# A change to a kernel

A Trainium2 kernel in raw Bass. Each change is traced through the code before it is run; then its result is given, and at the end why.

## The inputs

From the reference program:

~~~python
D_MODEL = 1024
BATCH = 1
SEQ = 512
DEPTH = 2
DEC_BATCH = 8
DEC_SEQ = 1
PAST_LEN = 4096
PAGE_SIZE = 128
N_A_LAYERS = DEPTH // 2
N_B_LAYERS = DEPTH - N_A_LAYERS
N_DENSE = (DEPTH + 1) // 2
N_MOE = DEPTH // 2
DN_HEADS = 6
DN_DK = 128
DN_DV = 128
DN_QK_DIM = DN_HEADS * DN_DK
DN_V_DIM = DN_HEADS * DN_DV
CONV_W = 4
CONV_DIM = 2 * DN_QK_DIM + DN_V_DIM
CHUNK = 64
MLA_HEADS = 6
Q_LORA = 384
KV_LORA = 256
QK_NOPE = 128
QK_ROPE = 64
V_HEAD = 128
ROPE_THETA = 10000.0
Q_BLOCK = 128
MLA_SCALE = (QK_NOPE + QK_ROPE) ** -0.5
N_MEM = 256
MEM_HEADS = 4
MEM_HD = 64
MEM_DIM = MEM_HEADS * MEM_HD
MIX_WIDTH = DN_V_DIM + MEM_DIM
IN_A = CONV_DIM + DN_V_DIM + 2 * DN_HEADS + MEM_DIM
IN_B = Q_LORA + MEM_DIM
D_FF = 2816
N_EXPERTS = 8
TOP_K = 2
D_FF_E = 1408
EPS = 1e-6
kernel_name = "yoco_gdn_mla_memory_decoder_step"
F32 = jnp.float32
~~~

The reference program's inputs, by name, type and shape:

~~~text
x_prompt: float32 [1, 512, 1024]
x_sample: float32 [8, 1, 1024]
cache_mem_k: float32 [2, 8, 256, 4, 64]
cache_mem_v: float32 [2, 8, 256, 4, 64]
cache_ckv: float32 [320, 128, 256]
cache_kpe: float32 [320, 128, 64]
state_delta: float32 [1, 8, 6, 128, 128]
state_conv: float32 [1, 8, 3, 2304]
page_table: int32 [8, 32]
mem_prompt: float32 [1, 256, 1024]
g_mix: float32 [2, 1024]
g_ffn: float32 [2, 1024]
g_final: float32 [1024]
w_in_a: float32 [1, 1024, 3340]
conv_w: float32 [1, 4, 2304]
a_log: float32 [1, 6]
dt_bias: float32 [1, 6]
g_onorm: float32 [1, 128]
w_in_b: float32 [1, 1024, 640]
g_qlora: float32 [1, 384]
w_q_b: float32 [1, 384, 1152]
g_kv: float32 [1024]
w_kv_a: float32 [1024, 320]
g_ckv: float32 [256]
w_uk: float32 [256, 6, 128]
w_uv: float32 [256, 6, 128]
g_mem: float32 [2, 1024]
w_mem_kv: float32 [2, 1024, 512]
w_out: float32 [2, 1024, 1024]
w_gate: float32 [1, 1024, 2816]
w_up: float32 [1, 1024, 2816]
w_down: float32 [1, 2816, 1024]
w_router: float32 [1, 1024, 8]
we_gate: float32 [1, 8, 1024, 1408]
we_up: float32 [1, 8, 1024, 1408]
we_down: float32 [1, 8, 1408, 1024]
~~~

## The kernel

This version passes the check below. Parts that the changes do not touch are left out, as marked.

~~~python
from contextlib import ExitStack
# ... lines 2 to 7 stand in the diff
ACT = mybir.ActivationFunctionType
X = mybir.AxisListType.X
P = 128
D = 1024
KT = D // P
S = 512
NB = 8
T = S + NB
# ... lines 16 to 21 left out
QKV = 3 * H
CONV = QKV * HD
IN_A = CONV + H * HD + 2 * H + 256
MEM = 256
# ... lines 26 to 31 left out
QHP = KV + ROPE
FE = 1408
FB = FE // P
DENSE_PARTS = 2
NE = 8
PAGES = 32
GP = 8
NG = PAGES // GP
PAIRS = NB * PAGES // 2
SP_PAIRS = PAGES // 2
# ... lines 42 to 47 stand in the diff
MEM_SCALE = MD ** -0.5
WS = 11
DS = 4
UW = 3 + S + NB * CW
# ... lines 52 to 57 left out
SLOTS = 176
ROWS = SLOTS // 2
PASSES = (2 * T + NE * (SLOTS - 1)) // SLOTS
ZROWS = -(-(PASSES + 1) * SLOTS // P)
ZFILL = 4
ZCOLS = 256
NGAIN = 8
NEG = -1e30
def build(nc, a, o):
    (y_prompt, y_sample, p_delta, p_conv, p_ckv, p_kpe, p_mem_k, p_mem_v, s_delta, s_conv, s_ckv, s_kpe) = o
# ... lines 68 to 85 stand in the diff
        convw = sb("convw", [P, QKV, 28])
        cnew = sb("cnew", [P, QKV, 11])
        g_on = sb("g_on", [P, 1])
        g_ql = sb("g_ql", [P, 3])
        g_ck = sb("g_ck", [P, 2])
        page_rows = sb("page_rows", [P, NB * NG], I32)
        page_f = sb("page_f", [P, NB * NG])
# ... lines 93 to 101 left out
        vnt = sb("vnt", [P, P])
        small = sb("small", [P, 1150])
        taken = [0]
        def bit(*shape):
            n = 1
            for k in shape:
                n *= k
            v = small[:, taken[0]:taken[0] + n]
            taken[0] += n
            if len(shape) == 2:
                v = v.rearrange("p (a b) -> p a b", a=shape[0])
            if len(shape) == 3:
                v = v.rearrange("p (a b c) -> p a b c", a=shape[0], b=shape[1])
            return v
# ... lines 116 to 129 left out
        olat, otmp = bit(2, NB * H), bit(2, H)
        lg, lgm, lgs, chosen = bit(5, NE), bit(5), bit(5), bit(5, NE)
        eq, oh, oh2, tv = bit(5, NE), bit(5, NE), bit(5, NE), bit(5)
        top1, top2 = bit(5), bit(5)
        atmax, atsum = bit(H, NT), bit(H, NT)
        assert taken[0] <= shared, taken
        taken[0] = 0
# ... lines 137 to 149 stand in the diff
                n *= s
            assert at % 4 == 0 and at + 4 * n <= arena_bytes, (at, shape)
            v = arena[:, at // 4:at // 4 + n]
            if len(shape) == 2:
                v = v.rearrange("p (a b) -> p a b", a=shape[0])
            if len(shape) == 3:
                v = v.rearrange("p (a b c) -> p a b c", a=shape[0], b=shape[1])
            return v, at + 4 * n
# ... lines 158 to 177 left out
        cout, _ = place(q, 2, 512)
        EG, q = place(q, S)
        DT, q = place(q, S)
        t1, _ = place(q, S)
# ... lines 182 to 184 left out
        lmw, q = place(q, 2 * LEVELS * P // 4)
        lmask = lmw.bitcast(U8).rearrange("p (l j) -> p l j", l=2 * LEVELS)
        sqb, q = place(gdn0, 2, T)
        nrb, q = place(q, 2, T)
# ... lines 189 to 207 stand in the diff
        kpeT, q = place(q, T)
        qn, q = place(q, H, T)
        qp, q = place(q, 3, T)
        wuk, q = place(q, 2, H * P)
# ... lines 212 to 229 left out
        more_slots, _ = place(after_mq1, PSLOTS - 1 - NG, GP * QHP)
        ckT, _ = place(q, AHEAD + 1, 4 * P)
        wkT, _ = place(q, H, 2 * P)
# ... lines 233 to 245 left out
        bank = [ctx.enter_context(nc.psum_tensor(f"bank{i}", [P, 512], F32))[:, :] for i in range(8)]
        bank_full = [sem(f"bank_full{i}") for i in range(8)]
        bank_free = [sem(f"bank_free{i}") for i in range(8)]
        w_loaded = [sem(f"w_loaded{i}") for i in range(WS)]
        w_used = [sem(f"w_used{i}") for i in range(WS)]
        d_loaded = [sem(f"d_loaded{i}") for i in range(DS)]
        d_used = [sem(f"d_used{i}") for i in range(DS)]
# ... lines 253 to 263 left out
        zeros = sem("zeros")
# ... lines 265 to 307 left out
        pool_step = sem("pool_step")
# ... lines 309 to 321 left out
        slot_ready = sem("slot_ready")
        table_ready = sem("table_ready")
        rows_out = sem("rows_out")
# ... lines 325 to 330 stand in the diff
        normed = sem("normed")
        rooted = sem("rooted")
        out_sq = sem("out_sq")
# ... lines 334 to 359 left out
        loops = {}
        def claim(pe, key, signal=None, pinned=None):
# ... lines 362 to 365 left out
            if n:
                pe.wait_ge(bank_free[b], n)
# ... lines 368 to 376 left out
        def filled(eng, key):
            b, _, s, v = result[key]
            eng.wait_ge(s, v)
# ... lines 380 to 382 left out
        def freed(eng, key):
            b, n, _, _ = result[key]
            eng.wait_ge(bank_free[b], n + 1)
        def weights_block(pe, key, rhs, spans):
# ... lines 387 to 391 left out
            pe.wait_ge(w_loaded[s], 16 * (n + 1))
            out = [claim(pe, (key, i), (w_used[s], n + 1)) for i in range(len(spans))]
            for kt in range(KT):
                for i, (lo, hi) in enumerate(spans):
# ... lines 396 to 401 stand in the diff
            def norm_sum(i, nth, ktiles=KT, src=None):
                src = hT if src is None else src
                pe.wait_ge(sq_done, nth)
# ... lines 405 to 430 left out
            for kt in range(KT):
# ... lines 432 to 434 left out
                mm.then_inc(full(("xT", kt)), 1)
# ... lines 436 to 673 left out
            def channel_mixer(name, parts):
                f0, w0, d0 = loops[name] = (list(uses), list(w_uses), [2 * loops["parts"]] * DS)
                assert w_turn[0] % WS == 0
                per = [8] * 4 + [7] * 4
# ... lines 678 to 849 left out
            for k in range(PAIRS + SP_PAIRS + LAG):
                if k + AHEAD < PAIRS:
                    turn_pair(k + AHEAD)
                before, at = k // SP_PAIRS - 1, k % SP_PAIRS
# ... lines 854 to 857 left out
                if 0 <= before < NB and at == 3:
                    pe.wait_ge(pdiag_ready, before + 1)
                    b = claim(pe, ("pmB", before))
                    pe.matmul(b[:, 0:H], ones[0:H, :], pdiag[0:H, :], start=True, stop=True).then_inc(full(("pmB", before)), 1)
                v = k - SP_PAIRS - LAG
                if 0 <= v:
                    sample, vpair = divmod(v, SP_PAIRS)
                    vG, vj = divmod(v, GP // 2)
                    values, _ = page_slot(vG)
# ... lines 867 to 876 left out
                if k < PAIRS:
                    n, pair = divmod(k, SP_PAIRS)
# ... lines 879 to 894 left out
                if v >= 0:
                    n, pair = sample, vpair
                    if pair == 1:
                        pe.wait_ge(psum_ready, n + 1)
                        b = claim(pe, ("ptot", n))
                        pe.matmul(b[:, 0:H], ones, psums, start=True, stop=True).then_inc(full(("ptot", n)), 1)
# ... lines 901 to 925 left out
            for name, src in (("ht", hT), ("xt", xT)):
# ... lines 927 to 933 left out
                if name == "ht":
                    pe.wait_ge(chosen_ready, 1)
                    b = claim(pe, "upto")
                    for t in range(NT + 2):
                        for u in range(min(t + 1, NT + 1)):
                            n = P if u < NT else NB
                            mm = pe.matmul(b[:, t * NE:(t + 1) * NE], (incl if u == t else ones)[0:n, :], chosen[0:n, u, :],
                                           start=(u == 0), stop=(u == min(t, NT)))
                    mm.then_inc(full("upto"), 1)
            def expert_tokens(g, b):
                for j in range(2):
                    for r in range(2):
# ... lines 946 to 951 stand in the diff
            pe.wait_ge(bank_free[6], uses[6])
            pe.wait_ge(bank_free[7], uses[7])
            while w_turn[0] % WS:
                w_turn[0] += 1
# ... lines 956 to 980 stand in the diff
                        pe.wait_ge(bank_free[bk], p * per[bk] + f0[bk] + 2 + i // 2)
                        for r in range(2):
# ... lines 983 to 996 stand in the diff
        @block.vector
        def _(dve):
            steps = [0]
            def link(ins):
                steps[0] += 1
                ins.then_inc(dve_step, 1)
                dve.wait_ge(dve_step, steps[0])
# ... lines 1004 to 1032 left out
            for kt in range(KT):
                b = filled(dve, ("xT", kt))
                dve.tensor_copy(xT[:, kt, 0:S], b).then_inc(free(("xT", kt)), 1)
            b = filled(dve, "xTs")
            dve.tensor_copy(xT[:, :, S:T], b[:, 0:KT * NB].rearrange("p (k n) -> p k n", k=KT)).then_inc(free("xTs"), 1)
# ... lines 1038 to 1040 left out
            def gate_inputs():
                b = filled(dve, "ba")
                dve.wait_ge(zeros, 3)
# ... lines 1044 to 1156 left out
                            dve.tensor_copy(St[:, i, :], b[:, 0:P]).then_inc(free(("ds", h, c)), 1)
# ... lines 1158 to 1235 left out
            def channel_mixer(name, parts):
                f0, w0, d0 = loops[name]
                per = [8] * 4 + [7] * 4
# ... lines 1239 to 1340 left out
            for k in range(PAIRS + SP_PAIRS + LAG + 4):
                if k + AHEAD < PAIRS:
                    turned(k + AHEAD)
                n, at = k // SP_PAIRS - 1, k % SP_PAIRS
                if 0 <= n < NB:
                    mine = own[:, n * H:(n + 1) * H]
                    exn, tot, Pp = exn2[:, n % 2, :], tot2[:, n % 2, :], Pp2[:, n % 2, :]
                    if at == 0:
                        b = filled(dve, ("sc", n))
                        dve.tensor_reduce(pmax, b[:, 0:PAGES * H].rearrange("p (g h) -> p h g", h=H), X, ALU.max).then_inc(pmax_ready, 1)
                    if at == 1:
                        bt = filled(dve, ("pmT", n))
                        dve.tensor_reduce(pmx[0:H, :], bt[0:H, 0:P], X, ALU.max).then_inc(free(("pmT", n)), 1)
                        freed(dve, ("pmT", n))
                        dve.tensor_scalar(pdiag[0:H, :], ident[0:H, 0:H], pmx[0:H, :], None, ALU.mult).then_inc(pdiag_ready, 1)
                    if at == 3:
# ... lines 1357 to 1363 left out
                        dve.tensor_tensor(Pp.rearrange("p (g h) -> p g h", h=H), pages, mxb.unsqueeze(1).to_broadcast([P, PAGES, H]),
                                          ALU.subtract).then_inc(free(("sc", n)), 1)
                    if at == 5:
# ... lines 1367 to 1369 left out
                        dve.tensor_reduce(psums, Pp.rearrange("p (g h) -> p h g", h=H), X, ALU.add).then_inc(psum_ready, 1)
                    if at == LAG + 2:
                        bt = filled(dve, ("ptot", n))
                        dve.tensor_tensor(tot, bt[:, 0:H], exn, ALU.add).then_inc(free(("ptot", n)), 1)
# ... lines 1374 to 1389 left out
            dve.tensor_copy(hT[:, 0:H, S:T], b[:, 0:H * NB].rearrange("p (h n) -> p h n", h=H)).then_inc(free("ov"), 1)
# ... lines 1391 to 1396 left out
            def over(v):
# ... lines 1398 to 1401 left out
            dve.tensor_copy(lg[0:NB, NT, :], b[0:NB, NT * NE:(NT + 1) * NE]).then_inc(free("rt"), 1)
            freed(dve, "rt")
            link(dve.tensor_reduce(lgm, lg, X, ALU.max))
            dve.tensor_tensor(lg, lg, over(lgm), ALU.subtract).then_inc(lg_ready, 1)
# ... lines 1406 to 1417 left out
            dve.tensor_tensor(chosen, oh, oh2, ALU.add).then_inc(chosen_ready, 1)
# ... lines 1419 to 1432 left out
            link(dve.tensor_tensor(upto2[:, 4:], upto1[:, 4:], upto1[:, 0:NE], ALU.add))
            link(dve.tensor_scalar(first, upto2[:, 3:3 + NE], float(SLOTS), -1.0, ALU.mult, ALU.add))
            dve.tensor_tensor(place_of, b[:, 0:5 * NE].rearrange("p (a b) -> p a b", a=5),
                              first.unsqueeze(1).to_broadcast([P, 5, NE]), ALU.add).then_inc(free("upto"), 1)
            freed(dve, "upto")
            for j, hot in enumerate((oh, oh2)):
# ... lines 1439 to 1466 stand in the diff
                n = P if t < NT else NB
                y1, y2 = back[0:n, 2 * t, :], back[0:n, 2 * t + 1, :]
                link(dve.scalar_tensor_tensor(out=y1, in0=y1, scalar=top1[0:n, t:t + 1], in1=xtok2[0:n, t, :],
                                              op0=ALU.mult, op1=ALU.add))
                dve.scalar_tensor_tensor(out=y1, in0=y2, scalar=top2[0:n, t:t + 1], in1=y1,
                                         op0=ALU.mult, op1=ALU.add).then_inc(summed, 1)
# ... lines 1473 to 1480 left out
        def _(act):
            steps = [0]
            def link(ins):
                steps[0] += 1
                ins.then_inc(act_step, 1)
                act.wait_ge(act_step, steps[0])
            def copy(key, dst, src=None, func=ACT.Copy, scale=1.0):
                b = filled(act, key)
                act.activation(dst, b[:, 0:dst.free_size()] if src is None else src(b), func, scale=scale).then_inc(free(key), 1)
            def squares(ready):
                for kt in range(KT):
                    ready(kt)
                    act.activation(hT[:, kt, :], xT[:, kt, :], ACT.Square).then_inc(sq_done, 1)
# ... lines 1494 to 1502 left out
            act.wait_ge(zeros, 3)
# ... lines 1504 to 1506 left out
            for l in range(2):
                for blk in range(4):
                    copy((("kv", l, blk), 0), memkT[:, l, blk, :] if blk < 2 else kvT[:, l, blk, :])
                for t in range(2):
                    b = filled(act, ("mtok", l, t))
                    act.activation(mkt[:, l, t, :], b[:, 0:MEM], ACT.Copy)
                    act.activation(memv[:, l, t, :], b[:, MEM:2 * MEM], ACT.Copy).then_inc(free(("mtok", l, t)), 1)
            rms(NORM_MIX0, D)
            def silu(blk):
                act.wait_ge(conv_y, CW * (blk + 1))
                y = Y[:, blk % 2, :]
                act.activation(qkv[:, blk, 0:S], y[:, 0:S], ACT.Silu).then_inc(qkv_ready, 1)
                act.activation(qkv[:, blk, S:T], y[:, S + 3::CW], ACT.Silu).then_inc(qkv_ready, 1)
            for blk in range(QKV + H + 2):
                keys = [(("a", blk), hf) for hf in range(2)]
                if blk < QKV:
# ... lines 1523 to 1529 left out
                    act.activation(u[:, S + 6:UW:CW], b[:, S - HALF:HALF], ACT.Copy).then_inc(free(keys[1]), 1)
# ... lines 1531 to 1536 left out
                if blk == 0:
# ... lines 1538 to 1540 left out
                    act.activation(E1, E1, ACT.Ln, bias=ones[:, 0:1]).then_inc(gate_ex, 1)
# ... lines 1542 to 1651 left out
            def channel_mixer(name, parts):
                f0, w0, d0 = loops[name]
                per = [8] * 4 + [7] * 4
                with act.Fori(0, parts) as e:
                    for f in range(FB):
                        k = 2 * f
                        act.wait_ge(w_used[k % WS], e * 2 + w0[k % WS] + k // WS + 1)
                        ago, back = (f - 2, 0) if f >= 2 else (FB - 1 - f, 1)
                        for j in (4 * ago + 2, 4 * ago + 3):
                            act.wait_ge(bank_free[j % 8], e * per[j % 8] + f0[j % 8] - back * per[j % 8] + j // 8 + 1)
                        for hf, (lo, hi) in enumerate(HALVES):
                            j = 4 * f + hf
                            act.activation(sg[:, f % 2, lo:hi], bank[j % 8][:, 0:HALF], ACT.Silu).then_inc(bank_free[j % 8], 1)
# ... lines 1665 to 1672 left out
            for b in range(8):
                act.wait_ge(bank_free[b], loops["dense"][0][b] + DENSE_PARTS * (8 if b < 4 else 7))
# ... lines 1675 to 1722 left out
            for k in range(PAIRS + SP_PAIRS + LAG + 2):
                if k + AHEAD < PAIRS:
                    turned(k + AHEAD)
                n, at = (k - SP_PAIRS - LAG) // SP_PAIRS - 1, (k - SP_PAIRS - LAG) % SP_PAIRS
# ... lines 1727 to 1730 left out
                n, at = k // SP_PAIRS - 1, k % SP_PAIRS
# ... lines 1732 to 1740 left out
            act.wait_ge(ck_out, 16 * 10)
            for name, dst in (("ht", htok), ("xt", xtok2)):
                for t in range(NT + 1):
                    n = P if t < NT else NB
# ... lines 1745 to 1773 stand in the diff
                act.activation(back[0:n, 2 * t + 1, :], back[0:n, 2 * t, :], ACT.Square, accum_out=outss[0:n, t:t + 1])\
                   .then_inc(out_sq, 1)
                act.wait_ge(out_sq, t + 1)
                act.activation(outss[0:n, t:t + 1], outss[0:n, t:t + 1], ACT.Sqrt, bias=epst[0:n, 0:1], scale=1.0 / D)\
# ... lines 1778 to 1783 stand in the diff
            mem_out_k = p_mem_k.rearrange("l b (t p) h d -> l (b t) p (h d)", p=P)
            mem_out_v = p_mem_v.rearrange("l b (t p) h d -> l (b t) p (h d)", p=P)
            for l in range(2):
                for t in range(2):
# ... lines 1788 to 1833 left out
            for h in range(H):
                if h:
                    filled(pool, ("outer", h - 1, 1))
                pool.tensor_tensor(kmask[0:NB], ktok[0:NB, h * P:(h + 1) * P].unsqueeze(1).to_broadcast([NB, NB, P]),
                                   ident[0:NB, 0:NB].unsqueeze(2).to_broadcast([NB, NB, P]), ALU.mult).then_inc(kmask_ready, 1)
# ... lines 1839 to 1842 left out
            pool.memset(qps, 0.0).then_inc(zeros, 1)
            pool.memset(zrow, 0.0).then_inc(zeros, 1)
            pool.wait_ge(zeros, 5)
            cells = slots.rearrange("(p a) (b c) -> p (a b) c", p=P, c=ZCOLS)
            per_fill = ZROWS * D // ZCOLS // ZFILL
            for z in range(ZFILL):
                pool.dma_start(cells[:, z * per_fill:(z + 1) * per_fill, :],
                               zrow.unsqueeze(1).to_broadcast([P, per_fill, ZCOLS])).then_inc(rows_out, 16)
# ... lines 1851 to 1872 left out
            pool.wait_ge(rows_out, 16 * ZFILL)
# ... lines 1874 to 1877 left out
            for t in range(NT + 1):
                n = P if t < NT else NB
                for j in range(2):
                    pool.indirect_dma_start(slots, bass.IndirectOffsetOnAxis(ap=slot[0:n, j, t:t + 1], axis=0),
                                            htok[0:n, t, :], None).then_inc(spread, 16)
            def pass_rows(p):
                return slots[bass.ds(p * SLOTS, SLOTS)].rearrange("(r q) c -> q r c", r=2)
            pool.wait_ge(spread, 160)
            pool.dma_start(hrow[0:ROWS], slots[0:SLOTS].rearrange("(r q) c -> q r c", r=2)).then_inc(hrow_in, 16)
# ... lines 1887 to 1897 stand in the diff
                    pool.wait_ge(rows_out, p * 16 + 16 * (ZFILL + 1))
            for t in range(NT + 1):
                n = P if t < NT else NB
                for j in range(2):
                    pool.indirect_dma_start(back[0:n, 2 * t + j, :], None, slots,
                                            bass.IndirectOffsetOnAxis(ap=slot[0:n, j, t:t + 1], axis=0)).then_inc(back_in, 16)
            for t in range(NT + 1):
                pool.wait_ge(normed, t + 1)
                if t < NT:
                    pool.dma_start(y_prompt[0, t * P:(t + 1) * P], back[:, 2 * t, :]).then_inc(out_done, 16)
                else:
                    pool.dma_start(y_sample.rearrange("n s c -> (n s) c"), back[0:NB, 2 * t, :]).then_inc(out_done, 16)
# ... lines 1910 to 1918 left out
        def _(sp):
            def load(dst, src, signal):
                sp.dma_start(dst, src).then_inc(signal, 16)
# ... lines 1922 to 1937 left out
            def weights(keys):
                for key in keys:
                    at, s, n = w_order.pop(0)
                    assert at == key
                    if n:
                        sp.wait_ge(w_used[s], n)
# ... lines 1944 to 1948 left out
                    elif kind == "a":
                        at = blk * P if blk < QKV + H else IN_A - MEM + (blk - QKV - H) * P
# ... lines 1951 to 1955 left out
                    elif kind == "ckv":
                        w = rows(a["w_kv_a"])[:, :, KV:KV + ROPE]
                        sp.dma_start(dst[:, :, 0:ROPE], w).then_inc(half_in, 16)
                        sp.wait_ge(half_in, 16)
# ... lines 1960 to 1982 left out
            sp.wait_ge(pd_out, 16 * H)
            for h in range(H):
                if h >= 2:
                    sp.wait_ge(sd_out[h % 2], 16 * (h // 2))
                load(Ssb[:, h % 2, :].rearrange("p (n v) -> p n v", n=NB),
                     a["state_delta"][0, :, h].rearrange("n k v -> k n v"), states_in[h % 2])
            def memory_rows(l):
# ... lines 1990 to 1992 left out
                for n in range(NB):
                    if n >= 2:
                        sp.wait_ge(kb_used, NB * l + n - 1)
                    load(Kb[:, n % 2], ck[n], kb_in[n % 2])
                    load(Vb[:, n], cv[n], v_in)
            def channel_mixer(name, parts, wg, wu, wd):
                f0, w0, d0 = loops[name]
                with sp.Fori(0, parts) as e:
                    for k in range(2 * FB):
                        s, r = k % WS, k // WS
                        sp.wait_ge(w_used[s], e * 2 + w0[s] + r)
                        load(w_ring[:, s, :, :], (wu if k % 2 else wg)(e, k // 2), w_loaded[s])
                    for i in range(KT):
                        s, r = i % DS, i // DS
                        sp.wait_ge(d_used[s], e * 2 + d0[s] + r)
                        load(d_ring[:, s, :].rearrange("p (f c) -> p f c", f=FB), wd(e, i), d_loaded[s])
            sp.wait_ge(on_done, H)
            for i in range(2):
                sp.wait_ge(sd_out[i], 16 * H // 2)
# ... lines 2012 to 2018 left out
            sp.wait_ge(d_used[DS - 1], loops["dense"][2][DS - 1] + 2 * DENSE_PARTS)
# ... lines 2020 to 2027 left out
            filled(sp, ("ao", H - 1))
            memory_rows(1)
            filled(sp, ("mos", 1))
            filled(sp, "ov")
            sp.wait_ge(rows_out, 16 * ZFILL)
            sp.wait_ge(ck_out, 16 * 10)
# ... lines 2034 to 2054 stand in the diff
        'w_gate', 'w_up', 'w_down', 'w_router', 'we_gate', 'we_up', 'we_down']
_OUTS = [(1, S, D), (NB, 1, D), (1, 1, H, HD, HD), (1, 1, CW - 1, CONV), (1, S, KV), (1, S, ROPE),
         (2, 1, MEM, MH, MD), (2, 1, MEM, MH, MD), (1, NB, H, HD, HD), (1, NB, CW - 1, CONV), (NB, 1, KV), (NB, 1, ROPE)]
# ... lines 2058 to 2064 stand in the diff
    f[:, 3 * P:4 * P] = np.where(i[None, :] <= i[:, None], 0.0, NEG)
    for base in (0, ROPE):
        for m in range(ROPE // 2):
# ... lines 2068 to 2074 stand in the diff
        sel[r, r] = 1.0
    masks = np.zeros((P, 2 * LEVELS, P), np.uint8)
    for lv in range(LEVELS):
        s = 1 << lv
# ... lines 2079 to 2100 left out
~~~

## The check

Each version is built for the chip and then run in the instruction-level simulator with its race detector on. The run must end, and the outputs must be finite and agree with the reference within bounds. A version can fail by a data race, a semaphore race, a deadlock, NaN or inf, wrong values, a read of memory that it has not written, or a refusal by the build. The simulator fills memory that was never written with NaN and refuses most reads of bytes that still belong to an earlier tile.

## Change 1, to the kernel above

~~~diff
--- before.py
+++ after.py
@@ -2,6 +2,7 @@
 import concourse.bass as bass
 from concourse import mybir
 F32 = mybir.dt.float32
+F32R = mybir.dt.float32r
 U8 = mybir.dt.uint8
 I32 = mybir.dt.int32
 ALU = mybir.AluOpType
@@ -42,6 +43,9 @@
 PSLOTS = 8
 AHEAD = 2
 LAG = 6
+BLOCKS = 2 * FB + KT
+SPLIT_AHEAD = 3
+GU_HIGH, D_HIGH = 4, 3
 EXPERT_USES = [6, 5, 6, 5, 4, 4, 6, 6]
 EPS = 1e-6
 MLA_SCALE = QH ** -0.5
@@ -68,18 +72,25 @@
     with ExitStack() as ctx:
         def sb(name, shape, dt=F32):
             return ctx.enter_context(nc.sbuf_tensor(name, shape, dt))[:]
+        base = {}
+        def fixed(name, shape, dt=F32):
+            t = sb(name, shape, dt)
+            base[name] = nc.sbuf_base - t.free_size() * 4
+            return t
+        def rounded(name, shape, over, at=0):
+            return nc.alloc_sbuf_tensor_at(name, [P] + list(shape), F32R, offset=base[over] + at)[:]
         def sem(name):
             return ctx.enter_context(nc.semaphore(name))
         slots = nc.dram_tensor("slots", (ZROWS * P, D), F32).ap()
-        xT = sb("xT", [P, KT, T])
-        hT = sb("hT", [P, KT, T])
-        w_ring = sb("w_ring", [P, WS, KT, P])
+        xT = fixed("xT", [P, KT, T])
+        hT = fixed("hT", [P, KT, T])
+        w_ring = fixed("w_ring", [P, WS, KT, P])
         memkT = sb("memkT", [P, 2, 2, MEM])
         memv = sb("memv", [P, 2, 2, MEM])
-        CF = sb("CF", [P, 5 * P + NE + PASSES + 1])
+        CF = sb("CF", [P, 5 * P + NE + PASSES + 2])
         order = CF[:, 5 * P:5 * P + NE]
         numbers = CF[:, 5 * P + NE:-1]
-        run = CF[:, 5 * P + NE + PASSES:]
+        run = CF[:, 5 * P + NE + PASSES + 1:]
         ident, ones, incl, cmask, rotT = (CF[:, i * P:(i + 1) * P] for i in range(5))
         sel = sb("sel", [SEL, SEL, P])
         gains = sb("gains", [P, KT, NGAIN])
@@ -137,13 +148,13 @@
         npass, upto1, upto2, first = bit(NE), bit(4 + NE), bit(4 + NE), bit(NE)
         place_of, slotf = bit(5, NE), bit(2, 5)
         slot = bit(2, 5).bitcast(I32)
-        cmp, tabf = bit(PASSES, NE), bit(PASSES + 1)
-        table = bit(PASSES + 1).bitcast(I32)
+        cmp, tabf = bit(PASSES + 1, NE), bit(PASSES + 2)
+        table = bit(PASSES + 2).bitcast(I32)
         outss = bit(5)
         assert taken[0] <= 600
         BGT = rstd[0:2 * H, :]
         arena_bytes = 102960
-        arena = sb("arena", [P, arena_bytes // 4])
+        arena = fixed("arena", [P, arena_bytes // 4])
         def place(at, *shape):
             n = 1
             for s in shape:
@@ -189,19 +200,29 @@
         Ssb, q = place(q, 2, NB * P)
         ktok, q = place(q, H * P)
         kmask, q = place(q, NB, P)
-        d_ring, q = place(arena_bytes // 4 * 4 - DS * FB * P * 4, DS, FB * P)
+        d_ring, q = place(arena_bytes // 32 * 32 - DS * FB * P * 4, DS, FB * P)
         actb, q = place(0, FB, T)
         sg, q = place(q, 2, T)
         xtok2, q = place(0, 5, D)
         gfin, q = place(q, D)
         back, _ = place(q, 10, D)
         htok, _ = place(q, 5, D)
-        acte, q = place(q, FB, SLOTS)
+        def placed(name, q, *shape):
+            _, end = place(q, *shape)
+            return rounded(name, shape, "arena", q), end
+        acteH, q = placed("acteH", q, FB, SLOTS)
         sge, q = place(q, 2, SLOTS)
         yTe, q = place(q, KT, SLOTS)
         yrow, q = place(q, 2, D)
-        hTe, q = place(q, KT, SLOTS)
+        hTeH, q = placed("hTeH", q, KT, SLOTS)
         hrow, q = place(q, 2, D)
+        acteL, q = placed("acteL", q, FB, SLOTS)
+        hTeL, q = placed("hTeL", q, KT, SLOTS)
+        d_high2, q = placed("d_high2", q, FB * P)
+        gu_high = [rounded(f"gu_high{i}", [KT, P], "xT", i * KT * P * 4) for i in range(GU_HIGH)]
+        d_high = [rounded(f"d_high{i}", [FB * P], "hT", i * FB * P * 4) for i in range(2)] + [d_high2]
+        w_low = rounded("w_low", [WS, KT, P], "w_ring")
+        d_low = rounded("d_low", [DS, FB * P], "arena", arena_bytes // 32 * 32 - DS * FB * P * 4)
         mq1, q = place(0, 2, T)
         after_mq1 = q
         ckvT, q = place(q, 2, T)
@@ -325,6 +346,10 @@
         spread = sem("spread")
         hrow_in = sem("hrow_in")
         hx = sem("hx")
+        high = sem("high")
+        split = sem("split")
+        h_high = sem("h_high")
+        act_split = sem("act_split")
         yx = sem("yx")
         back_in = sem("back_in")
         summed = sem("summed")
@@ -396,6 +421,26 @@
                     mm = pe.matmul(out[i][:, 0:hi - lo], w_ring[:, s, kt, :], rhs[:, kt, lo:hi],
                                    start=(kt == 0), stop=(kt == KT - 1))
             mm.then_inc(w_used[s], 1)
+        def block_parts(m):
+            if m < 2 * FB:
+                return w_ring[:, m % WS], w_low[:, m % WS], gu_high[m % GU_HIGH]
+            i = m - 2 * FB
+            return d_ring[:, i % DS], d_low[:, i % DS], d_high[i % D_HIGH]
+        def block_loaded(eng, p, m):
+            f0, w0, d0 = loops["experts"]
+            if m < 2 * FB:
+                eng.wait_ge(w_loaded[m % WS], p * 32 + 16 * (w0[m % WS] + m // WS + 1))
+            else:
+                i = m - 2 * FB
+                eng.wait_ge(d_loaded[i % DS], p * 32 + 16 * (d0[i % DS] + i // DS + 1))
+        def high_free(eng, p, m):
+            f0, w0, d0 = loops["experts"]
+            down = m >= 2 * FB
+            i, of, ring, used, base, total = (m - 2 * FB, D_HIGH, DS, d_used, d0, KT) if down else (m, GU_HIGH, WS, w_used, w0, 2 * FB)
+            last, back = i - of, 0
+            if last < 0:
+                last, back = max(x for x in range(total) if x % of == i % of), 1
+            eng.wait_ge(used[last % ring], p * 2 + base[last % ring] + last // ring + 1 - 2 * back)
         block = ctx.enter_context(nc.Block())
         @block.tensor
         def _(pe):
@@ -946,6 +991,10 @@
                         mm = pe.transpose(b[:, j * SLOTS + r * ROWS:j * SLOTS + (r + 1) * ROWS],
                                           hrow[0:ROWS, r, (2 * g + j) * P:(2 * g + j + 1) * P], ident[0:ROWS, 0:ROWS])
                 mm.then_inc(hx, 1)
+            def product(out, w_low, w_high, x_low, x_high, first, last):
+                pe.matmul(out, w_high, x_high, start=first, stop=False)
+                pe.matmul(out, w_high, x_low, start=False, stop=False)
+                return pe.matmul(out, w_low, x_high, start=False, stop=last)
             pe.wait_ge(hrow_in, 16)
             for g in range(4):
                 expert_tokens(g, claim(pe, ("hx", g), (hx, g + 1), pinned=6 + g % 2))
@@ -956,25 +1005,24 @@
             f0, w0, d0 = loops["experts"] = (list(uses), list(w_uses), [2 * loops["parts"]] * DS)
             per = EXPERT_USES
             pe.wait_ge(table_ready, 1)
-            n_passes = pe.value_load(table[0:1, PASSES:PASSES + 1], min_val=1, max_val=PASSES)
+            n_passes = pe.value_load(table[0:1, PASSES + 1:PASSES + 2], min_val=1, max_val=PASSES)
             with pe.Fori(0, PASSES) as p:
                 with pe.If(p < n_passes):
                     for k in range(2 * FB):
-                        s, r = k % WS, k // WS
                         f, bk = k // 2, 2 * (k % 2) + k // 2 % 2
-                        pe.wait_ge(w_loaded[s], p * 32 + 16 * (w0[s] + r + 1))
+                        _, low, top = block_parts(k)
+                        pe.wait_ge(split, p * BLOCKS + k + 1)
                         pe.wait_ge(bank_free[bk], p * per[bk] + f0[bk] + f // 2)
                         for kt in range(KT):
-                            mm = pe.matmul(bank[bk][:, 0:SLOTS], w_ring[:, s, kt, :], hTe[:, kt, :],
-                                           start=(kt == 0), stop=(kt == KT - 1))
-                        mm.then_inc(w_used[s], 1)
+                            mm = product(bank[bk][:, 0:SLOTS], low[:, kt, :], top[:, kt, :], hTeL[:, kt, :], hTeH[:, kt, :],
+                                         kt == 0, kt == KT - 1)
+                        mm.then_inc(w_used[k % WS], 1)
                     pe.wait_ge(hrow_in, p * 16 + 32)
                     for g in range(4):
                         bk = 6 + g % 2
                         pe.wait_ge(bank_free[bk], p * per[bk] + f0[bk] + g // 2)
                         expert_tokens(g, bank[bk])
-                    for bk in (2, 3):
-                        pe.wait_ge(bank_free[bk], p * per[bk] + f0[bk] + per[bk])
+                    pe.wait_ge(act_split, p * FB + FB + 1)
                     def results(i):
                         bk = 6 + i % 2
                         pe.wait_ge(bank_free[4 + i % 2], p * 4 + f0[4 + i % 2] + i // 2 + 1)
@@ -983,14 +1031,15 @@
                             mm = pe.transpose(bank[bk][0:ROWS, r * P:(r + 1) * P], yTe[:, i, r * ROWS:(r + 1) * ROWS], ident)
                         mm.then_inc(yx, 1)
                     for i in range(KT):
-                        s, r = i % DS, i // DS
                         bk = 4 + i % 2
-                        pe.wait_ge(d_loaded[s], p * 32 + 16 * (d0[s] + r + 1))
+                        _, low, top = block_parts(2 * FB + i)
+                        pe.wait_ge(split, p * BLOCKS + 2 * FB + i + 1)
                         pe.wait_ge(bank_free[bk], p * 4 + f0[bk] + i // 2)
                         for f in range(FB):
-                            mm = pe.matmul(bank[bk][:, 0:SLOTS], d_ring[:, s, f * P:(f + 1) * P], acte[:, f, :],
-                                           start=(f == 0), stop=(f == FB - 1))
-                        mm.then_inc(d_used[s], 1)
+                            c = slice(f * P, (f + 1) * P)
+                            mm = product(bank[bk][:, 0:SLOTS], low[:, c], top[:, c], acteL[:, f, :], acteH[:, f, :],
+                                         f == 0, f == FB - 1)
+                        mm.then_inc(d_used[i % DS], 1)
                         if i:
                             results(i - 1)
                     results(KT - 1)
@@ -1439,28 +1488,47 @@
                 link(dve.tensor_tensor(hot, hot, place_of, ALU.mult))
                 link(dve.tensor_reduce(slotf[:, j, :], hot, X, ALU.add))
             dve.tensor_copy(slot, slotf).then_inc(slot_ready, 1)
-            link(dve.tensor_tensor(cmp[0:1], upto2[0:1, 4:].unsqueeze(1).to_broadcast([1, PASSES, NE]),
-                                   numbers[0:1].unsqueeze(2).to_broadcast([1, PASSES, NE]), ALU.is_le))
-            link(dve.tensor_reduce(tabf[0:1, 0:PASSES], cmp[0:1], X, ALU.add))
-            link(dve.tensor_scalar(tabf[0:1, 0:PASSES], tabf[0:1, 0:PASSES], float(NE - 1), None, ALU.min))
-            link(dve.tensor_copy(tabf[0:1, PASSES:PASSES + 1], upto2[0:1, 3 + NE:4 + NE]))
+            link(dve.tensor_tensor(cmp[0:1], upto2[0:1, 4:].unsqueeze(1).to_broadcast([1, PASSES + 1, NE]),
+                                   numbers[0:1].unsqueeze(2).to_broadcast([1, PASSES + 1, NE]), ALU.is_le))
+            link(dve.tensor_reduce(tabf[0:1, 0:PASSES + 1], cmp[0:1], X, ALU.add))
+            link(dve.tensor_scalar(tabf[0:1, 0:PASSES + 1], tabf[0:1, 0:PASSES + 1], float(NE - 1), None, ALU.min))
+            link(dve.tensor_copy(tabf[0:1, PASSES + 1:PASSES + 2], upto2[0:1, 3 + NE:4 + NE]))
             dve.tensor_copy(table[0:1], tabf[0:1]).then_inc(table_ready, 1)
+            def low_part(p, m):
+                raw_block, low, top = block_parts(m % BLOCKS)
+                dve.wait_ge(high, p * BLOCKS + m + 1)
+                dve.tensor_tensor(low, raw_block, top.bitcast(F32), ALU.subtract).then_inc(split, 1)
+            def token_low(g):
+                pair = slice(2 * g, 2 * g + 2)
+                dve.tensor_tensor(hTeL[:, pair, :], bank[6 + g % 2][:, 0:2 * SLOTS].rearrange("p (a b) -> p a b", a=2),
+                                  hTeH[:, pair, :].bitcast(F32), ALU.subtract).then_inc(bank_free[6 + g % 2], 1)
+            for m in range(SPLIT_AHEAD):
+                low_part(0, m)
+            for g in range(4):
+                dve.wait_ge(h_high, g + 1)
+                token_low(g)
             dve.wait_ge(table_ready, 1)
-            n_passes = dve.value_load(table[0:1, PASSES:PASSES + 1], min_val=1, max_val=PASSES)
+            n_passes = dve.value_load(table[0:1, PASSES + 1:PASSES + 2], min_val=1, max_val=PASSES)
             f0, w0, d0 = loops["experts"]
             per = EXPERT_USES
             with dve.Fori(0, PASSES) as p:
                 with dve.If(p < n_passes):
-                    dve.wait_ge(d_used[DS - 1], p * 2 + d0[DS - 1])
-                    for f in range(FB):
-                        k, bg, bu = 2 * f + 1, f % 2, 2 + f % 2
-                        dve.wait_ge(w_used[k % WS], p * 2 + w0[k % WS] + k // WS + 1)
-                        dve.wait_ge(bank_free[bg], p * per[bg] + f0[bg] + f // 2 + 1)
-                        dve.tensor_tensor(acte[:, f, :], sge[:, f % 2, :], bank[bu][:, 0:SLOTS], ALU.mult)\
-                           .then_inc(bank_free[bu], 1)
-                    for i in range(KT):
-                        dve.wait_ge(d_used[i % DS], p * 2 + d0[i % DS] + i // DS + 1)
-                        dve.tensor_copy(yTe[:, i, :], bank[4 + i % 2][:, 0:SLOTS]).then_inc(bank_free[4 + i % 2], 1)
+                    for m in range(BLOCKS):
+                        low_part(p, m + SPLIT_AHEAD)
+                        if m < 2 * FB and m % 2:
+                            f, bg, bu = m // 2, m // 2 % 2, 2 + m // 2 % 2
+                            dve.wait_ge(w_used[m % WS], p * 2 + w0[m % WS] + m // WS + 1)
+                            dve.wait_ge(bank_free[bg], p * per[bg] + f0[bg] + f // 2 + 1)
+                            dve.tensor_tensor(sge[:, f % 2, :], sge[:, f % 2, :], bank[bu][:, 0:SLOTS], ALU.mult)\
+                               .then_inc(bank_free[bu], 1)
+                        if m == 2 * FB - 1:
+                            for g in range(4):
+                                dve.wait_ge(h_high, p * 4 + g + 5)
+                                token_low(g)
+                        if m >= 2 * FB:
+                            i = m - 2 * FB
+                            dve.wait_ge(d_used[i % DS], p * 2 + d0[i % DS] + i // DS + 1)
+                            dve.tensor_copy(yTe[:, i, :], bank[4 + i % 2][:, 0:SLOTS]).then_inc(bank_free[4 + i % 2], 1)
             dve.wait_ge(back_in, 160)
             dve.wait_ge(gfin_in, 16)
             for t in range(NT + 1):
@@ -1745,29 +1813,47 @@
                     for j in range(2):
                         b = filled(act, (name, t, j))
                         act.activation(dst[0:n, t, j * 512:(j + 1) * 512], b[0:n, :], ACT.Copy).then_inc(free((name, t, j)), 1)
+            def high_part(p, m):
+                if m >= BLOCKS:
+                    p, m = p + 1, m - BLOCKS
+                raw_block, _, top = block_parts(m)
+                block_loaded(act, p, m)
+                high_free(act, p, m)
+                act.activation(top, raw_block, ACT.Copy).then_inc(high, 1)
+            def result_rows(p, i):
+                act.wait_ge(yx, p * KT + i + 1)
+                act.activation(yrow[0:ROWS, :, i * P:(i + 1) * P],
+                               bank[6 + i % 2][0:ROWS, 0:2 * P].rearrange("p (a b) -> p a b", a=2),
+                               ACT.Copy).then_inc(bank_free[6 + i % 2], 1)
+            def token_high(g):
+                act.activation(hTeH[:, 2 * g:2 * g + 2, :], bank[6 + g % 2][:, 0:2 * SLOTS].rearrange("p (a b) -> p a b", a=2),
+                               ACT.Copy).then_inc(h_high, 1)
+            for m in range(SPLIT_AHEAD):
+                high_part(0, m)
             for g in range(4):
-                copy(("hx", g), hTe[:, 2 * g:2 * g + 2, :].rearrange("p a b -> p (a b)"))
+                act.wait_ge(hx, g + 1)
+                token_high(g)
             f0, w0, d0 = loops["experts"]
             per = EXPERT_USES
             act.wait_ge(table_ready, 1)
-            n_passes = act.value_load(table[0:1, PASSES:PASSES + 1], min_val=1, max_val=PASSES)
+            n_passes = act.value_load(table[0:1, PASSES + 1:PASSES + 2], min_val=1, max_val=PASSES)
             with act.Fori(0, PASSES) as p:
                 with act.If(p < n_passes):
-                    for f in range(FB):
-                        k, bg, bu = 2 * f, f % 2, 2 + f % 2
-                        act.wait_ge(w_used[k % WS], p * 2 + w0[k % WS] + k // WS + 1)
-                        act.wait_ge(bank_free[bu], p * per[bu] + f0[bu] + f // 2)
-                        act.activation(sge[:, f % 2, :], bank[bg][:, 0:SLOTS], ACT.Silu).then_inc(bank_free[bg], 1)
-                    for g in range(4):
-                        act.wait_ge(hx, p * 4 + 4 + g + 1)
-                        act.activation(hTe[:, 2 * g:2 * g + 2, :].rearrange("p a b -> p (a b)"), bank[6 + g % 2][:, 0:2 * SLOTS],
-                                       ACT.Copy).then_inc(bank_free[6 + g % 2], 1)
-                    act.wait_ge(rows_out, p * 16 + 16 * ZFILL)
-                    for i in range(KT):
-                        act.wait_ge(yx, p * KT + i + 1)
-                        act.activation(yrow[0:ROWS, :, i * P:(i + 1) * P],
-                                       bank[6 + i % 2][0:ROWS, 0:2 * P].rearrange("p (a b) -> p a b", a=2),
-                                       ACT.Copy).then_inc(bank_free[6 + i % 2], 1)
+                    for m in range(BLOCKS):
+                        high_part(p, m + SPLIT_AHEAD)
+                        if m < 2 * FB and m % 2 == 0:
+                            f, bg = m // 2, m // 2 % 2
+                            act.wait_ge(w_used[m % WS], p * 2 + w0[m % WS] + m // WS + 1)
+                            act.wait_ge(act_split, p * FB + max(0, f - 1) + 1)
+                            act.activation(sge[:, f % 2, :], bank[bg][:, 0:SLOTS], ACT.Silu).then_inc(bank_free[bg], 1)
+                        if m == 2 * FB - 1:
+                            for g in range(4):
+                                act.wait_ge(hx, p * 4 + 4 + g + 1)
+                                token_high(g)
+                            act.wait_ge(rows_out, p * 16 + 16 * ZFILL)
+                        if m > 2 * FB:
+                            result_rows(p, m - 2 * FB - 1)
+                    result_rows(p, KT - 1)
             for t in range(NT + 1):
                 n = P if t < NT else NB
                 act.wait_ge(summed, t + 1)
@@ -1778,6 +1864,7 @@
                    .then_inc(rooted, 1)
         @block.gpsimd
         def _(pool):
+            pool.memset(vnt, 0.0).then_inc(act_split, 1)
             pool.memset(GB, 0.0).then_inc(zeros, 1)
             pool.memset(epst[:, 0:1], EPS).then_inc(zeros, 1)
             pool.memset(epst[:, 1:2], EPS * HD).then_inc(zeros, 1)
@@ -1887,11 +1974,19 @@
             f0, w0, d0 = loops["experts"]
             per = EXPERT_USES
             pool.wait_ge(table_ready, 1)
-            n_passes = pool.value_load(table[0:1, PASSES:PASSES + 1], min_val=1, max_val=PASSES)
+            n_passes = pool.value_load(table[0:1, PASSES + 1:PASSES + 2], min_val=1, max_val=PASSES)
             with pool.Fori(0, PASSES) as p:
                 with pool.If(p < n_passes):
                     pool.wait_ge(hx, p * 4 + 4)
                     pool.dma_start(hrow[0:ROWS], pass_rows(p + 1)).then_inc(hrow_in, 16)
+                    for f in range(FB):
+                        bu = 2 + f % 2
+                        pool.wait_ge(bank_free[bu], p * per[bu] + f0[bu] + f // 2 + 1)
+                        pool.tensor_tensor(acteH[:, f, :], sge[:, f % 2, :], ones[:, 0:1].to_broadcast([P, SLOTS]), ALU.mult)\
+                            .then_inc(pool_step, 1)
+                        pool.wait_ge(pool_step, p * FB + f + 1)
+                        pool.tensor_tensor(acteL[:, f, :], sge[:, f % 2, :], acteH[:, f, :].bitcast(F32), ALU.subtract)\
+                            .then_inc(act_split, 1)
                     for bk in (6, 7):
                         pool.wait_ge(bank_free[bk], p * per[bk] + f0[bk] + per[bk])
                     pool.dma_start(pass_rows(p), yrow[0:ROWS]).then_inc(rows_out, 16)
@@ -2034,21 +2129,34 @@
             load(gfin, a["g_final"].partition_broadcast(P), gfin_in)
             f0, w0, d0 = loops["experts"]
             sp.wait_ge(table_ready, 1)
-            n_passes = sp.value_load(table[0:1, PASSES:PASSES + 1], min_val=1, max_val=PASSES)
+            def load_block(p, m, e):
+                if m < 2 * FB:
+                    s, r = m % WS, m // WS
+                    if m == 2 * FB - 1:
+                        sp.wait_ge(d_used[0], p * 2 + d0[0])
+                    sp.wait_ge(w_used[s], p * 2 + w0[s] + r)
+                    w = a["we_up" if m % 2 else "we_gate"][0][bass.ds(e, 1), :, m // 2 * P:(m // 2 + 1) * P]
+                    load(w_ring[:, s, :, :], w.rearrange("a (k p) c -> p (a k) c", p=P), w_loaded[s])
+                else:
+                    i = m - 2 * FB
+                    s, r = i % DS, i // DS
+                    if i:
+                        sp.wait_ge(d_used[s], p * 2 + d0[s] + r)
+                    w = a["we_down"][0][bass.ds(e, 1), :, i * P:(i + 1) * P]
+                    load(d_ring[:, s, :].rearrange("p (f c) -> p f c", f=FB), w.rearrange("a (f p) c -> p (a f) c", p=P),
+                         d_loaded[s])
+            e = sp.value_load(table[0:1, 0:1], min_val=0, max_val=NE - 1)
+            for m in range(SPLIT_AHEAD):
+                load_block(0, m, e)
+            n_passes = sp.value_load(table[0:1, PASSES + 1:PASSES + 2], min_val=1, max_val=PASSES)
             with sp.Fori(0, PASSES) as p:
                 with sp.If(p < n_passes):
                     e = sp.value_load(table[0:1, bass.ds(p, 1)], min_val=0, max_val=NE - 1)
-                    for k in range(2 * FB):
-                        s, r = k % WS, k // WS
-                        sp.wait_ge(w_used[s], p * 2 + w0[s] + r)
-                        w = a["we_up" if k % 2 else "we_gate"][0][bass.ds(e, 1), :, k // 2 * P:(k // 2 + 1) * P]
-                        load(w_ring[:, s, :, :], w.rearrange("a (k p) c -> p (a k) c", p=P), w_loaded[s])
-                    for i in range(KT):
-                        s, r = i % DS, i // DS
-                        sp.wait_ge(d_used[s], p * 2 + d0[s] + r)
-                        w = a["we_down"][0][bass.ds(e, 1), :, i * P:(i + 1) * P]
-                        load(d_ring[:, s, :].rearrange("p (f c) -> p f c", f=FB), w.rearrange("a (f p) c -> p (a f) c", p=P),
-                             d_loaded[s])
+                    for m in range(SPLIT_AHEAD, BLOCKS):
+                        load_block(p, m, e)
+                    e = sp.value_load(table[0:1, bass.ds(p + 1, 1)], min_val=0, max_val=NE - 1)
+                    for m in range(SPLIT_AHEAD):
+                        load_block(p + 1, m, e)
 _INS = ['x_prompt', 'x_sample', 'cache_mem_k', 'cache_mem_v', 'cache_ckv', 'cache_kpe', 'state_delta', 'state_conv',
         'page_table', 'mem_prompt', 'g_mix', 'g_ffn', 'g_final', 'w_in_a', 'conv_w', 'a_log', 'dt_bias', 'g_onorm',
         'w_in_b', 'g_qlora', 'w_q_b', 'g_kv', 'w_kv_a', 'g_ckv', 'w_uk', 'w_uv', 'g_mem', 'w_mem_kv', 'w_out',
@@ -2058,7 +2166,7 @@
 def constants():
     import numpy as np
     i = np.arange(P)
-    f = np.zeros((P, 5 * P + NE + PASSES + 1), np.float32)
+    f = np.zeros((P, 5 * P + NE + PASSES + 2), np.float32)
     f[:, 0:P] = np.eye(P)
     f[:, P:2 * P] = 1.0
     f[:, 2 * P:3 * P] = i[:, None] <= i[None, :]
@@ -2068,7 +2176,7 @@
             f[base + m + ROPE // 2, 4 * P + base + m] = -1.0
             f[base + m, 4 * P + base + m + ROPE // 2] = 1.0
     f[:, 5 * P:5 * P + NE] = NE - np.arange(NE)
-    f[:, 5 * P + NE:-1] = np.arange(PASSES)
+    f[:, 5 * P + NE:-1] = np.arange(PASSES + 1)
     f[:, -1] = i % (P // GP)
     sel = np.zeros((SEL, SEL, P), np.float32)
     for r in range(SEL):
~~~

### Trace

1. Hunks in order.
- Names: `F32R`; constants `BLOCKS = 30`, `SPLIT_AHEAD = 3`, `GU_HIGH = 4`, `D_HIGH = 3`.
- `fixed` and `rounded` make F32R tensors over `xT`, `hT`, `w_ring` and `arena`. `CF`, `cmp`, `tabf` and `table` grow.
- `d_ring` moves. New `acteH/L`, `hTeH/L`, `d_high2`, `gu_high`, `d_high`, `w_low`, `d_low`. Semaphores `high`, `split`, `h_high`, `act_split`.
- PE: `product` issues three matmuls and waits on `split` and `act_split`.
- DVE: `low_part`, `token_low`, the product into `sge`. ACT: `high_part`, `token_high`, `result_rows`.
- Pool: `vnt` memset, `acteH` and `acteL`. SP: `load_block` with three blocks prefetched. `constants` grows by one number.

2. Arena bytes. `gfin` ends at 24576. `acteH` 24576–32320, `sge` –33728, `yTe` –39360, `yrow` –47552, `hTeH` –53184, `hrow` –61376, `acteL` –69120, `hTeL` –74752, `d_high2` –80384. `d_ring` starts at 102944 − 22528 = 80416, so 32 bytes are spare. `gu_high` takes 16384 of xT's 16640 bytes, `d_high[0:2]` 11264 of hT's 16640. Every rounded offset is a multiple of 32. Whether `nc.sbuf_base - size` is the arena's true start, 102960 being no multiple of 32, depends on the builder; the Trainium skill does not say, and no fault may rest on it.

3. Table. PASSES = (1040 + 1400)//176 = 13. `numbers` is `CF[:, 648:-1]`, 14 columns, filled with `np.arange(PASSES + 1)`; `run` is column 662, the last. `table` holds 15: entries 0..13 experts, 14 the count, and all engines read `PASSES + 1`. SP's `bass.ds(p + 1, 1)` reaches 13, written and clamped to NE−1. In bounds. Under `taken[0] <= 600`, growth is 10 words.

4. Early reuse of xT and hT. ACT writes `gu_high` in `high_part(0, 0..2)` after its own "ht" and "xt" copies, each of which waits for PE's transposes, so the last printed reads of xT and hT have finished. `d_high` comes later still. `htok` (24576–45056) lies under `acteH`, `sge`, `yTe` and `yrow`; their first writes depend on `hrow_in`, issued after `pool.wait_ge(spread, 160)`. Nothing is clobbered.

5. Counts of weights. PE increments each `w_used` twice and each `d_used` twice per pass, since 22/11 = 2 and 8/4 = 2. `high_free` at p=0, m=0: last = −4 becomes 20, slot 9, threshold w0[9]+2−2 = w0[9]. At m=4: block 0, w0[0]+1. For down i=0: block 6, slot 2, p*2+d0+0; i=3: block 0, +1. Each waits for exactly the last reader of that high buffer. `w_low` overwrites `w_ring` in place only after `high`, and SP reloads only after `w_used`, which follows `split`. Is the prefetch at p+1 right? SP waits `(p+1)*2 + w0[s]`, blocks 11..13 of pass p. It is.

6. Deadlock, gate side. ACT trip m first does `high_part(m+3)`, which needs PE done with block m−1. Block m−1 needs `split` m, given at DVE trip m−4, and its bank, freed four blocks earlier: the Silu or product of block m−5. Both lie behind. Silu f waits `act_split >= p*11 + max(0,f-1) + 1`; f=2 needs Pool's f=0, whose DVE product was trip 1. Pass 1, f=0 needs 12, which is the memset's one plus eleven. No circle.

7. Deadlock, down side. ACT trip 25 does `high_part(28)`, i=6, needing down 3. PE order is down0, down1, results0, down2, results1, down3. results1 needs yTe 1 from DVE trip 23, whose `low_part(26)` needs ACT trip 23. `result_rows(0)` at ACT trip 23 needs results0, hence down1 and yTe 0 from DVE trip 22. Trip 26 (i=7) needs down 4: `bank_free[4]` +2 from yTe 2 at DVE trip 24. Trips 27..29 split the next pass's blocks, loaded after SP's down 7, which waits down 3. The last trip plus `result_rows(p, KT-1)` finishes eight results. The chain moves.

8. Banks 6 and 7 now have two incrementers: DVE in `token_low`, ACT in `result_rows`. Can one stand in for the other? Token g=2 is gated by +1 from `token_low(0)`; results wait for +2 plus i//2, after both tokens; the next tokens come after PE, which needs the full +6. ACT's increment needs `yx`, issued only after PE's +2 wait. So the alternation is forced. Bank reads by ACT then DVE are ordered by `h_high`, which keeps clear of the collision the Trainium skill's PSUM page describes.

9. Are `hTeH/L` ready and not overwritten early? Before the loop PE waits `bank_free[6]` and `[7]` at `uses`, incremented by `token_low`. In a pass `token_high` waits `hx`, incremented after all gate and up matmuls; the Trainium skill's tensor engine page has matmuls complete in program order. The next pass is covered by the results' +2 waits.

10. Activations. DVE multiplies `sge` by the up bank, one PSUM operand, after ACT's `bank_free[bg]`. Pool waits `bank_free[bu]`, writes `acteH` from SBUF operands only, waits `pool_step >= p*11+f+1`, writes `acteL`. PE waits `act_split >= p*11+12`. Next-pass writes of `acteH` follow a DVE product that followed PE's later `w_used`. Was `pool_step` incremented earlier? That semaphore exists already, and its other uses, if any, stand in left-out lines; no other printed line increments it, and Pool's block opens without a `link`. An earlier count would empty the wait, but none is shown.

11. `pool.memset(vnt, 0.0)` is new at Pool's start. Later writers of `vnt` are left out; DVE and ACT both wait `zeros >= 3`, whose increments come from later Pool instructions, and the GPSIMD engine is in-order per core over its own partitions. Acceptable.

12. End and arithmetic. `back` (24576–65536) is gathered by Pool after its waits on banks 6 and 7 and on `rows_out`, so `token_low`, `yrow` and all results are finished; the surplus prefetch touches only `gu_high` and `w_ring`. `product` starts only on its first matmul and stops only on its last; high·high + high·low + low·high drops only low·low, a tiny term. All six operand kinds are written as F32R by ACT, DVE or Pool before PE reads them.

13. Weighing. No printed line yields a fault that is certain. The riskiest new access is Pool's read of `acteH`, closed by `pool.wait_ge(pool_step, p * FB + f + 1)` if the count starts at zero; next is the arena base. The forecast is that the version passes, with a data race from a stale `pool_step` count as the main alternative.

Verdict before the run: it passes the check (chance of passing: 75 in 100).

### Result

The version passed the check.

## Why change 1 passed

A near version was refused by the build:

~~~text
AssertionError: SBUF tensor d_low_61 offset=205680 not aligned to 32
  line 2203, in kernel: build(nc, aps, outs)
  line 225, in build: d_low = rounded("d_low", [DS, FB * P], "arena", arena_bytes // 4 * 4 - DS * FB * P * 4)
  line 81, in rounded: return nc.alloc_sbuf_tensor_at(name, [P] + list(shape), F32R, offset=base[over] + at)[:]
~~~

From that version to this one:

~~~diff
--- before.py
+++ after.py
@@ -201,5 +201,5 @@
         ktok, q = place(q, H * P)
         kmask, q = place(q, NB, P)
-        d_ring, q = place(arena_bytes // 4 * 4 - DS * FB * P * 4, DS, FB * P)
+        d_ring, q = place(arena_bytes // 32 * 32 - DS * FB * P * 4, DS, FB * P)
         actb, q = place(0, FB, T)
         sg, q = place(q, 2, T)
@@ -223,5 +223,5 @@
         d_high = [rounded(f"d_high{i}", [FB * P], "hT", i * FB * P * 4) for i in range(2)] + [d_high2]
         w_low = rounded("w_low", [WS, KT, P], "w_ring")
-        d_low = rounded("d_low", [DS, FB * P], "arena", arena_bytes // 4 * 4 - DS * FB * P * 4)
+        d_low = rounded("d_low", [DS, FB * P], "arena", arena_bytes // 32 * 32 - DS * FB * P * 4)
         mq1, q = place(0, 2, T)
         after_mq1 = q
@@ -2133,4 +2133,6 @@
                 if m < 2 * FB:
                     s, r = m % WS, m // WS
+                    if m == 2 * FB - 1:
+                        sp.wait_ge(d_used[0], p * 2 + d0[0])
                     sp.wait_ge(w_used[s], p * 2 + w0[s] + r)
                     w = a["we_up" if m % 2 else "we_gate"][0][bass.ds(e, 1), :, m // 2 * P:(m // 2 + 1) * P]
@@ -2139,5 +2141,6 @@
                     i = m - 2 * FB
                     s, r = i % DS, i // DS
-                    sp.wait_ge(d_used[s], p * 2 + d0[s] + r)
+                    if i:
+                        sp.wait_ge(d_used[s], p * 2 + d0[s] + r)
                     w = a["we_down"][0][bass.ds(e, 1), :, i * P:(i + 1) * P]
                     load(d_ring[:, s, :].rearrange("p (f c) -> p f c", f=FB), w.rearrange("a (f p) c -> p (a f) c", p=P),
~~~

Rule, from the message: a tensor placed with `alloc_sbuf_tensor_at` as `rounded` calls it here must start at a multiple of 32 bytes. The only alignment test in the `place` helper is `at % 4 == 0`, and `rounded` has none, so nothing in the kernel's own helpers guards this.

The near version put `d_low` at `arena_bytes // 4 * 4 - DS * FB * P * 4` = 102960 − 22528 = 80432 within the arena. The message's 205680 gives an arena base of 125248 = 3914·32, so the whole 16-byte remainder comes from the expression. With `arena_bytes // 32 * 32` the offset is 102944 − 22528 = 80416 = 2513·32, absolute 205664. The other rounded offsets are multiples of 32 as well.

`d_ring` moves by the same expression. It has to: `low_part` reads `d_ring` and writes `d_low` over the same bytes, so a shift of one alone would set them 16 bytes apart. The move down also stays clear of `d_high2`, which ends at 80384.

In the loop, `split` and `act_split` gate the matmuls, and `high_free` gates reuse of the high buffers. The near version differs in its SP waits too, but it was refused while building, so its own waits were never run.

On a chip. No chip run of this version is shown, and a pass in the simulator leaves that open.

The trace in hindsight. The forecast was right. Step 2 decided it: its layout sum reproduces, ending at 80384 with `d_ring` at 80416, and it noted every rounded offset as a multiple of 32. It left the arena's base open; the message gives the computed base, 205680 − 80432 = 125248, which divides by 32.

Step 12 is false in "All six operand kinds": the printed products read eight, `w_low`, `d_low`, `gu_high`, `d_high`, `hTeH`, `hTeL`, `acteH`, `acteL`.

Step 10 rested on left-out lines for `pool_step`, and step 11 for later writers of `vnt`; the pass shows neither failed in the simulator.

To carry over. When a change lays new tensors over an existing allocation at computed byte offsets, compute each absolute start modulo the allocator's 32 bytes, and move any buffer that is rewritten in place by the same expression.
